# A change to a kernel

A Trainium2 kernel in Tile. Each change is traced through the code before it is run; then its result is given, and at the end why.

## The inputs

From the reference program:

~~~python
D_MODEL = 1024
BATCH = 1
SEQ = 1024
DEPTH = 2
GRID_W = 64
CTX_LEN = 256
HEAD_DIM = 64
N_GROUPS = 4
GROUP_W = D_MODEL // N_GROUPS
HEADS_A = GROUP_W // HEAD_DIM
KV_A = HEADS_A // 2
HEADS_B = GROUP_W // HEAD_DIM
KV_B = HEADS_B // 2
D_HYENA = GROUP_W
D_FNET = GROUP_W
FNET_GROUP_DIM = 64
FNET_GROUPS = D_FNET // FNET_GROUP_DIM
WINDOW = 128
BLOCK = 128
ROPE_THETA = 10000.0
HYENA_BANDS = 8
HYENA_EMB = 2 * HYENA_BANDS + 1
HYENA_HIDDEN = 64
HYENA_FAST_DECAY = 0.3
HYENA_SLOW_DECAY = 1.5
HYENA_TARGET = 1e-2
D_FF = ((8 * D_MODEL // 3 + 63) // 64) * 64
PROJ_SIZES = (HEADS_A * HEAD_DIM, KV_A * HEAD_DIM, KV_A * HEAD_DIM,
              HEADS_B * HEAD_DIM, KV_B * HEAD_DIM, KV_B * HEAD_DIM,
              3 * D_HYENA, D_FNET)
D_PROJ = sum(PROJ_SIZES)
DEEPNORM_ALPHA = (2 * DEPTH) ** 0.25
DEEPNORM_BETA = (8 * DEPTH) ** -0.25
LN_EPS = 1e-6
NEG_INF = -1e30
kernel_name = "hybrid_dit_parallel_groups"
~~~

The reference program's inputs, by name, type and shape:

~~~text
x: float32 [1, 1024, 1024]
c: float32 [1, 1024]
ctx: float32 [1, 256, 1024]
c_ctx: float32 [1024]
w_ada: float32 [2, 1024, 6144]
b_ada: float32 [2, 6144]
w_in: float32 [2, 1024, 2048]
sink_a: float32 [2, 4]
q_norm_g: float32 [2, 64]
k_norm_g: float32 [2, 64]
hy_conv_w: float32 [2, 3, 768]
hy_conv_b: float32 [2, 768]
hy_f_w1: float32 [2, 17, 64]
hy_f_b1: float32 [2, 64]
hy_f_freq: float32 [2, 64]
hy_f_w2: float32 [2, 64, 64]
hy_f_b2: float32 [2, 64]
hy_f_w3: float32 [2, 64, 512]
hy_skip: float32 [2, 256]
fnet_w: float32 [2, 256, 256]
fnet_b: float32 [2, 256]
out_norm_g: float32 [2, 1024]
w_out: float32 [2, 1024, 1024]
b_out: float32 [2, 1024]
ln1_g: float32 [2, 1024]
ln1_b: float32 [2, 1024]
ffn_w_up: float32 [2, 1024, 5504]
ffn_b_up: float32 [2, 5504]
ffn_conv_w: float32 [2, 3, 5504]
ffn_conv_b: float32 [2, 5504]
ffn_w_down: float32 [2, 2752, 1024]
ffn_b_down: float32 [2, 1024]
ln2_g: float32 [2, 1024]
ln2_b: float32 [2, 1024]
~~~

## The kernel

This version passes the check below. Parts that the changes do not touch are left out, as marked.

~~~python
import math
from contextlib import ExitStack
import numpy as np
import concourse.bass as bass
import concourse.bass_isa as bass_isa
import concourse.tile as tile
from concourse import mybir
from concourse._compat import with_exitstack
FT = mybir.dt.float32
FR = mybir.dt.float32r
F16 = mybir.dt.float16
BF = mybir.dt.bfloat16
I32 = mybir.dt.int32
AF = mybir.ActivationFunctionType
OP = mybir.AluOpType
AX = mybir.AxisListType
PSUM = bass.MemoryType.PSUM
DRAM = bass.MemoryType.DRAM
D = 1024
L = 1024
LC = 256
NX = 8
NCT = 2
NT = NX + NCT
DFF = 2752
NJ = 22
# ... lines 27 to 32 stand in the diff
class Kernel:
    def __init__(self, ctx, tc, a, dbg=None, upto=None):
        self.ctx, self.tc, self.nc, self.a = ctx, tc, tc.nc, a
        self.dbg = dbg or {}
        self.upto = upto
    def pool(self, name, es=None, bufs=1, space=None, side=None):
        kw = {} if space is None else {"space": space}
        if side:
            kw["side"] = side
        if space is not DRAM:
            kw["reuse_waits"] = "tile"
        return (es or self.ctx).enter_context(self.tc.tile_pool(name=name, bufs=bufs, **kw))
# ... lines 45 to 47 left out
    def pow2(self, bound, pool, name, least=2.0 ** -60, top=15):
# ... lines 49 to 52 left out
        nc.vector.tensor_scalar(t[:, 1], t[:, 2], least, 2.0 ** (1 - top), op0=OP.max, op1=OP.mult)
# ... lines 54 to 57 left out
    def split(self, hi, lo, src, scale, hi_eng="act", lo_eng="dve"):
        nc = self.nc
        if hi_eng == "act":
            nc.scalar.activation(hi, src, AF.Copy, scale=scale)
        else:
            nc.vector.tensor_scalar(hi, src, scale, None, op0=OP.mult)
        nc.vector.scalar_tensor_tensor(lo, src, scale, hi, op0=OP.mult, op1=OP.subtract)
    def consts(self):
# ... lines 66 to 69 left out
        self.identh = p.tile([128, 128], F16, name="identh")
# ... lines 71 to 79 left out
        self.mask = p.tile([128, 2, 128], BF, name="mask")
        nc.vector.tensor_scalar(self.mask, mk, -(2.0 ** 50), None, op0=OP.mult)
        self.bigi = p.tile([128, 128], BF, name="bigi")
        nc.vector.tensor_scalar(self.bigi, self.identf, 2.0 ** 50, None, op0=OP.mult)
        self.dram = self.pool("dram", space=DRAM)
# ... lines 85 to 89 left out
        self.sides = [("left", "right"), ("right", "left")]
# ... lines 91 to 93 left out
    def silu_c(self):
# ... lines 95 to 98 left out
        self.cs = p.tile([128, 8, 32], FT, name="cs")
        nc.vector.memset(self.cs, 0.0)
        for r in range(2):
# ... lines 102 to 108 stand in the diff
            nc.gpsimd.memset(bt, 0.0)
            src = a["b_ada"][l, g * 2048:(g + 1) * 2048].rearrange("(j n) -> j n", j=4)
# ... lines 111 to 117 stand in the diff
                    c = g * 2048 + i * 1024
                    nc.sync.dma_start(w, a["w_ada"][l, kt * 128:(kt + 1) * 128, c:c + 1024])
                    for j in range(2):
                        k = 2 * i + j
                        nc.tensor.matmul(ps[32 * k:32 * k + 32, :], self.cs[:, kt, :], w[:, j * 512:(j + 1) * 512],
                                         start=(kt == 0), stop=(kt == 7))
            row = sp.tile([128, 512], FT, name="adr", bufs=1)
            nc.vector.tensor_add(row, ps, bt)
# ... lines 126 to 132 stand in the diff
                dst = self.mod[l][:, r, g * 16:(g + 1) * 16].rearrange("p (j i) -> p i j", j=4)
                nc.vector.tensor_copy(dst, pt.rearrange("p i (j q) -> p i j q", j=4)[:, :, :, r])
        self.dump(f"mod{l}", self.mod[l])
# ... lines 136 to 145 left out
    def normed(self, xn, xt, sp, eng="dve"):
# ... lines 147 to 149 left out
        if eng == "dve":
            nc.vector.tensor_scalar(xn, xt, mu, r, op0=OP.subtract, op1=OP.mult)
        else:
            nc.vector.scalar_tensor_tensor(mv[:, 4:5], mu, -1.0, r, op0=OP.mult, op1=OP.mult)
            nc.scalar.activation(xn, xt, AF.Identity, scale=r, bias=mv[:, 4:5])
    def h_vectors(self, l, half):
        nc, sp = self.nc, self.cp
# ... lines 157 to 172 left out
    def make_h(self, xns, hh, hl, t0, v, r, tp, pp, tag="hps", bufs=2, eng="act"):
        nc = self.nc
        n = len(xns) * 128
        for kt in range(8):
            ps = pp.tile([128, 512], FT, name=tag, bufs=bufs)
            for i, xn in enumerate(xns):
# ... lines 179 to 181 left out
            nc.scalar.activation(hi, ps[:, :n], AF.Identity, scale=s, bias=b)
            tmp = tp.tile([128, 512], FT, name="htmp", bufs=2)
            if eng == "act":
                nc.scalar.activation(tmp[:, :n], ps[:, :n], AF.Identity, scale=s, bias=b)
            else:
                nc.vector.tensor_scalar(tmp[:, :n], ps[:, :n], s, b, op0=OP.mult, op1=OP.add)
            nc.gpsimd.tensor_tensor(hl[:, kt, t0:t0 + n], tmp[:, :n], hi, op=OP.subtract)
    def begin(self, l):
        self.p1 = ExitStack()
        side = self.sides[l][0]
        hp = self.pool("hp", self.p1, side=side)
        self.H = [hp.tile([128, 8, L + LC], F16, name=n) for n in ("hh", "hl")]
        self.mp = self.pool("mp", self.p1, space=PSUM, side=side)
# ... lines 195 to 201 stand in the diff
            sp = self.pool("ns", es, bufs=4)
            xns = []
            def norm(t):
                xt = tp.tile([128, D], FT, name="xt", bufs=3)
                nc.sync.dma_start(xt, self.src(0, t))
                xn = xp.tile([128, D], FT, name="xn")
                self.normed(xn, xt, sp)
# ... lines 209 to 215 stand in the diff
            for t0, n, r in ((0, 4, 0), (4, 4, 0), (8, 2, 1)):
                self.make_h(xns[t0:t0 + n], *self.H, t0 * 128, self.hv[0], r, tp, self.mp, "zps", 3, "dve")
    def load_w(self, src, width, hl_pool, sp, name, kts=8, tag=None):
        nc = self.nc
        hi = hl_pool.tile([128, kts, width], F16, name=(tag or name) + "h")
        lo = hl_pool.tile([128, kts, width], F16, name=(tag or name) + "l")
# ... lines 222 to 225 left out
        for i in range(n):
# ... lines 227 to 229 left out
            raws.append(raw)
# ... lines 231 to 238 left out
        for i in range(n):
            s = slice(i * per, (i + 1) * per)
# ... lines 241 to 243 left out
    def run(self, out):
        for l in range(2):
            self.l = l
            self.p2 = ExitStack()
# ... lines 248 to 254 stand in the diff
            self.ffn(l, out)
            if self.upto == l:
                self.p1.close()
                return
    def project(self, l):
        nc, a = self.nc, self.a
        A, B = self.sides[l]
        nt = NT if l == 0 else NX
        self.gain_vectors(l)
        d = self.dram
        self.qkv = [{n: d.tile([128] + s, F16, name=f"{n}{ch}{l}") for n, s in
                     (("qT", [4, nt * 128]), ("ql", [4, nt, 64]), ("kT", [2, NT * 128]), ("vh", [2, NT, 65]),
                      ("vl", [2, NT, 64]))} for ch in range(2)]
        self.oTd = [d.tile([128, 8, nt * 128], F16, name=f"oTd{i}{l}") for i in range(2)]
        x0d = d.tile([nt * 128, 256], FT, name=f"x0d{l}")
        self.zfd = [d.tile([128, 2, nt * 128], FT, name=f"zfd{i}{l}") for i in range(2)]
        self.asc = {}
        hh, hl = self.H
        v, hinv, hbound = self.hv
        with ExitStack() as eu:
            u = self.pool("bgu", eu, side=B).tile([128, nt, 256], FT, name="u")
            self.filter_spectrum(l)
            es = self.p1
            wh = self.pool("wh", es, bufs=2, side=A)
            sp = self.pool("ms", es, bufs=2, side=A)
            ef = es.enter_context(ExitStack())
            cp = self.pool("fmc", ef, side=A)
            tp = self.pool("fmt", ef, bufs=2, side=A)
            pp = self.mp
            cw = cp.tile([128, 6, 4], FT, name="cw")
            nc.sync.dma_start(cw, a["k_hycw"][l])
            toks = [(0, 512), (512, 512), (1024, 256)][:3 if nt > NX else 2]
            conv = {}
            def token_major(src, f, dst=None, dst_d=None):
                for t0 in range(0, nt, 4):
                    n = min(4, nt - t0)
                    ps = pp.tile([128, 4, 128], FT, name="ftp", bufs=1)
                    for i in range(n):
                        nc.tensor.transpose(ps[:, i, :], src[:, (t0 + i) * 128:(t0 + i + 1) * 128], self.identf)
                    if dst is not None:
                        nc.scalar.activation(dst[:, t0:t0 + n, f * 128:(f + 1) * 128], ps[:, :n], AF.Copy)
                    else:
                        o = tp.tile([128, 4, 128], FT, name="x0t")
                        nc.scalar.activation(o[:, :n], ps[:, :n], AF.Copy)
                        nc.sync.dma_start(dst_d[t0 * 128:(t0 + n) * 128, f * 128:(f + 1) * 128]
                                          .rearrange("(t p) c -> p t c", p=128), o[:, :n])
            for ch in (6, 5, 4, 7, 2, 3, 0, 1):
# ... lines 302 to 304 left out
                if ch < 4:
                    if ch == 2:
                        ef.close()
                        tp = self.pool("qkv", es, bufs=2, side=A)
                    zb = sp.tile([128, 1], FT, name="zb")
                    nc.vector.scalar_tensor_tensor(zb, self.wmax, 1024.0, hbound, op0=OP.mult, op1=OP.mult)
                    self.qkv_chunk(l, ch, hh, hl, whi, wlo, sc, zb, tp)
                    continue
                for g in range(2):
                    f = (ch - 4) * 2 + g
                    fs = slice(g * 128, (g + 1) * 128)
                    if ch < 7:
                        zs = cp.tile([128, nt * 128], FT, name="zs", bufs=2)
                    for t0, n in toks:
                        c = slice(t0, t0 + n)
                        ps = pp.tile([128, 512], FT, name="zps", bufs=3)
                        self.mm3(ps[:, :n], whi[:, :, fs], wlo[:, :, fs], hh[:, :, c], hl[:, :, c])
                        if ch == 7:
                            zh = tp.tile([128, 512], FR, name="zfh", bufs=1)[:, :n]
                            zl = tp.tile([128, 512], FR, name="zfl", bufs=1)[:, :n]
                            nc.scalar.activation(zh, ps[:, :n], AF.Copy, scale=sc)
                            nc.vector.scalar_tensor_tensor(zl, ps[:, :n], sc, zh.bitcast(FT),
                                                           op0=OP.mult, op1=OP.subtract)
                            nc.sync.dma_start(self.zfd[0][:, g, c], zh.bitcast(FT))
                            nc.sync.dma_start(self.zfd[1][:, g, c], zl.bitcast(FT))
                        else:
                            nc.scalar.activation(zs[:, c], ps[:, :n], AF.Copy, scale=sc)
                    if ch == 7:
                        continue
                    cv = cp.tile([128, nt * 128], FT, name="cv" if ch == 6 else "cx", bufs=2 if ch == 6 else 1)
                    conv[f] = cv
                    nc.scalar.activation(cv, zs, AF.Identity, scale=cw[:, f, 1:2], bias=cw[:, f, 3:4])
                    for t0, n in ((0, L), (L, LC))[:2 if nt > NX else 1]:
# ... lines 338 to 345 left out
                    elif ch == 4:
                        token_major(cv, g, dst_d=x0d)
            self.scores_scale(l)
            with self.tc.high_priority(offset=100000):
                self.hyena(l, u, x0d)
        with self.tc.high_priority(offset=100000):
            self.fnet(l)
        self.p1.close()
    def mm3(self, ps, ah, al, bh, bl, first=True, last=True):
        nc = self.nc
        n = ah.shape[1]
        for kt in range(n):
            nc.tensor.matmul(ps, ah[:, kt], bh[:, kt], start=first and kt == 0, stop=False)
            nc.tensor.matmul(ps, ah[:, kt], bl[:, kt], start=False, stop=False)
            nc.tensor.matmul(ps, al[:, kt], bh[:, kt], start=False, stop=last and kt == n - 1)
    def qkv_chunk(self, l, ch, hh, hl, whi, wlo, sc, zb, tp):
        nc, a = self.nc, self.a
        g, kv = ch // 2, ch % 2
        p, dst, pp = self.cp, self.qkv[g], self.mp
        n = 2 if kv else 4
        w = n * 64
        nq = NT if l == 0 or kv else NX
# ... lines 368 to 377 left out
        S, self.asc[ch] = self.pow2(b, p, "s" + i, least=1.0, top=10)
        if kv:
            Sv, self.asc[ch + 4] = self.pow2(zb, p, "sv" + i, top=15)
        for t0 in range(0, nq, 4):
            m = min(4, nq - t0)
            blk = slice(t0 * 128, (t0 + m) * 128)
            T4 = tp.tile([128, n, 512], F16, name="T4")
            if kv:
                vh4 = tp.tile([128, 2, 4, 65], F16, name="vh4")
                vl4 = tp.tile([128, 2, 4, 64], F16, name="vl4")
                nc.gpsimd.memset(vh4[:, :, :, 64:65], 1.0)
            else:
                ql4 = tp.tile([128, 4, 4, 64], F16, name="ql4")
            for t in range(t0, t0 + m, 2):
                ps = pp.tile([128, 2, 256], FT, name="zps", bufs=3)
                for j in range(2):
                    c = slice((t + j) * 128, (t + j + 1) * 128)
                    self.mm3(ps[:, j], hh[:, :, c], hl[:, :, c], whi, wlo)
                z = tp.tile([128, 2, 256], FT, name="zt")
                nc.scalar.activation(z, ps, AF.Copy, scale=sc)
# ... lines 398 to 408 left out
                if t < NX:
# ... lines 410 to 423 left out
                pt = pp.tile([128, 2 * n, 128], F16, name="tps", bufs=1)
                for j in range(2):
                    s = src[:, j].rearrange("p (h e) -> p h e", e=64)
                    o = t - t0 + j
                    D2 = tp.tile([128, 4, 2, 64], F16, name="D2")[:, :n]
                    if kv:
                        nc.scalar.activation(D2[:, :, 0], s, AF.Copy, scale=S)
                        nc.vector.scalar_tensor_tensor(D2[:, :, 1], s, S, D2[:, :, 0], op0=OP.mult, op1=OP.subtract)
                        vv = z[:, j, 128:256].rearrange("p (h e) -> p h e", h=2)
                        self.split(vh4[:, :, o, 0:64], vl4[:, :, o], vv, Sv)
                    else:
                        nc.scalar.activation(D2, s[:, :, None, :].to_broadcast([128, 4, 2, 64]), AF.Copy, scale=S)
                        nc.vector.scalar_tensor_tensor(ql4[:, :, o], s, S, D2[:, :, 0], op0=OP.mult, op1=OP.subtract)
                    for h in range(n):
                        nc.tensor.transpose(pt[:, 2 * h + j], D2[:, h].rearrange("p a e -> p (a e)"), self.identh)
                nc.scalar.activation(T4[:, :, (t - t0) * 128:(t - t0 + 2) * 128],
                                     pt.rearrange("p (h j) d -> p h (j d)", h=n), AF.Copy)
            nc.sync.dma_start(dst["kT" if kv else "qT"][:, :, blk], T4[:, :, :m * 128])
            if kv:
                nc.sync.dma_start(dst["vh"][:, :, t0:t0 + m], vh4[:, :, :m])
                nc.sync.dma_start(dst["vl"][:, :, t0:t0 + m], vl4[:, :, :m])
            else:
                nc.sync.dma_start(dst["ql"][:, :, t0:t0 + m], ql4[:, :, :m])
    def scores_scale(self, l):
        nc, a, p = self.nc, self.a, self.cp
        self.al = []
        for g in range(2):
            al = p.tile([128, 4], FT, name=f"al{g}{l}")
            nc.vector.tensor_mul(al[:, 0:1], self.asc[2 * g], self.asc[2 * g + 1])
            nc.vector.tensor_scalar(al[:, 0:1], al[:, 0:1], 0.125, None, op0=OP.mult)
            nc.vector.reciprocal(al[:, 1:2], al[:, 0:1])
            nc.vector.tensor_scalar(al[:, 2:3], al[:, 1:2], 7.0, None, op0=OP.mult)
            self.al.append(al)
        self.sink = p.tile([128, 4], FT, name=f"sink{l}")
        nc.sync.dma_start(self.sink, bcast(a["sink_a"][l]))
        nc.vector.tensor_scalar(self.sink, self.sink, self.al[0][:, 1:2], None, op0=OP.mult)
    def attend(self, l):
        nc = self.nc
        A, B = self.sides[l]
        with ExitStack() as es:
            tp = self.pool("atm", es, bufs=2, side=A)
            pt = self.pool("atp", es, space=PSUM, side=A)
            rest = [(0, 1), (0, 2), (1, 0), (1, 1), (1, 2)] if l == 0 else []
            self.att_main(l, tp, pt, rest)
            self.p2.close()
            self.h2e = ExitStack()
            nt = NT if l == 0 else NX
            h2 = self.pool("h2p", self.h2e, side=B)
            self.H2 = [h2.tile([128, 8, nt * 128], F16, name=n) for n in ("h2h", "h2l")]
            self.woe = ExitStack()
            self.load_wo(l, self.pool("wo", self.woe, side=B))
    def att_main(self, l, tp, pt, rest):
        nc, a = self.nc, self.a
        nq = NT if l == 0 else NX
        tgroups = ((0, 8), (8, 2))[:2 if nq > NX else 1]
        blocks = ((0, 4), (4, 4), (8, 2))[:3 if nq > NX else 2]
        units = {}
        og = {}
        def unit(ch, kv):
            s, d = {}, self.qkv[ch]
            for n, shape in (("qT", [128, 2, nq * 128]), ("kT", [128, NT * 128]), ("k2", [128, NT * 128]),
                             ("qlT", [128, 2, nq * 128]), ("ql", [128, 2, nq, 66]), ("vh", [128, NT, 65]),
                             ("vl", [128, NT, 64])):
                s[n] = tp.tile(shape, F16, name=n)
            hs = slice(2 * kv, 2 * kv + 2)
            nc.sync.dma_start(s["qT"], d["qT"][:, hs])
            nc.sync.dma_start(s["kT"], d["kT"][:, kv])
            nc.sync.dma_start(s["ql"][:, :, :, 0:64], d["ql"][:, hs])
            nc.sync.dma_start(s["k2"][0:64], d["kT"][0:64, kv])
            nc.gpsimd.memset(s["k2"][64:66], 8.0)
            nc.gpsimd.memset(s["k2"][64:65], 2.0 ** 15)
            nc.sync.dma_start(s["vh"], d["vh"][:, kv])
            nc.sync.dma_start(s["vl"], d["vl"][:, kv])
            s["es"] = tp.tile([128, nq, 2], FT, name="es")
            return s
        def top(ch, h):
            if h % 2 == 0:
                units[ch, h // 2] = unit(ch, h // 2)
            s, al, sink = units[ch, h // 2], self.al[ch], self.sink
            qT, kT, ql, qlT = s["qT"], s["kT"], s["ql"], s["qlT"]
            j = h % 2
            M = tp.tile([128, nq, 3], FT, name="M")
            nc.gpsimd.memset(M, -3e38)
            for t in range(nq):
                qb = qT[:, j, t * 128:(t + 1) * 128]
                if t >= NX:
                    parts = [(8, 10)]
                elif ch == 0:
                    parts = [(max(t - 1, 0), min(t + 2, NX)), (8, 10)]
# ... lines 513 to 519 stand in the diff
                    nc.tensor.matmul(ps[:, :n], qb, kT[:, k0 * 128:k1 * 128], start=True, stop=not masks,
                                     skip_group_check=bool(masks))
                    for b, m in masks:
                        nc.tensor.matmul(ps[:, (b - k0) * 128:(b - k0 + 1) * 128], self.bigi, self.mask[:, m],
                                         start=False, stop=True, skip_group_check=True)
                    nc.vector.tensor_reduce(M[:, t, i:i + 1], ps[:, :n], axis=AX.X, op=OP.max)
            m = tp.tile([128, 3, nq], FT, name="mm")
            nc.vector.tensor_reduce(m[:, 0], M, axis=AX.X, op=OP.max)
            if ch == 0:
                nc.vector.tensor_scalar(m[:, 0], m[:, 0], sink[:, h:h + 1], None, op0=OP.max)
            nc.vector.tensor_scalar(m[:, 1], m[:, 0], al[:, 2:3], None, op0=OP.subtract)
            nc.vector.tensor_scalar(ql[:, j, :, 64], m[:, 1], -(2.0 ** -15), None, op0=OP.mult)
            nc.vector.scalar_tensor_tensor(m[:, 2], ql[:, j, :, 64], 2.0 ** 15, m[:, 1], op0=OP.mult, op1=OP.add)
            nc.vector.tensor_scalar(ql[:, j, :, 65], m[:, 2], -0.125, None, op0=OP.mult)
            if ch == 0:
                nc.vector.tensor_scalar(m[:, 0], ql[:, j, :, 64], 2.0 ** 15, sink[:, h:h + 1],
                                        op0=OP.mult, op1=OP.add)
# ... lines 537 to 591 stand in the diff
                nc.vector.reciprocal(d, d)
            else:
                nc.vector.reciprocal(d, po[:, :nb, 64])
            nc.vector.tensor_scalar(d, d, self.asc[2 * ch + 5], None, op0=OP.mult)
            if h == 0 and b0 == 0:
                og[ch] = tp.tile([128, nq, 256], FT, name="og", bufs=1)
# ... lines 598 to 621 stand in the diff
        gn = p.tile([128, 8], FT, name=f"gn{l}")
        nc.sync.dma_start(gn, a["k_ong"][l])
        b = p.tile([128, 2], FT, name=f"gnb{l}")
        nc.vector.tensor_reduce(b[:, 0:1], gn, axis=AX.X, op=OP.max, apply_absolute_value=True)
        nc.vector.tensor_scalar(b[:, 0:1], b[:, 0:1], 16.0, None, op0=OP.mult)
        self.allmax(b[:, 1:2], b[:, 0:1])
# ... lines 628 to 634 stand in the diff
            st = tp.tile([128, 6], FT, name="gst", bufs=2)
            nc.vector.bn_stats(st, o[:, t0 + t])
            nc.vector.bn_aggr(mv[:, t], st)
        ms = tp.tile([128, 2, 4], FT, name="gms", bufs=2)[:, :, :n]
        nc.vector.tensor_mul(ms[:, 0], mv[:, :, 0], mv[:, :, 0])
        nc.vector.scalar_tensor_tensor(ms[:, 0], ms[:, 0], EPS, mv[:, :, 1], op0=OP.add, op1=OP.add)
        nc.gpsimd.tensor_tensor(ms[:, 1], ms[:, 0], self.mhalf[:, :n], op=OP.pow)
        whole = hl is not None
        if not whole:
            hl = tp.tile([128, 2, 2, 512], F16, name="fin", bufs=2)
# ... lines 645 to 651 stand in the diff
                c0, c1, na = (0, L, NX) if t0 < NX else (L, L + LC, NCT)
                s0 = t0 if t0 < NX else t0 - NX
                dst = [hl[:, x, i, c0:c1].rearrange("p (d c) -> p c d", c=na)[:, s0:s0 + n] for x in range(2)]
            else:
                dst = [hl[:, x, i, :n * 128].rearrange("p (c d) -> p c d", c=n) for x in range(2)]
            gs = self.gn[:, 2 * g + i:2 * g + i + 1]
            nc.scalar.activation(dst[0], ps[:, :n], AF.Copy, scale=gs)
            nc.vector.scalar_tensor_tensor(dst[1], ps[:, :n], gs, dst[0], op0=OP.mult, op1=OP.subtract)
        if not whole:
            for x in range(2):
                nc.sync.dma_start(self.oTd[x][:, 2 * g:2 * g + 2, t0 * 128:(t0 + n) * 128], hl[:, x, :, :n * 128])
# ... lines 663 to 669 left out
    def load_wo(self, l, p):
        nc, a = self.nc, self.a
        self.wo = []
        for i in range(2):
# ... lines 674 to 676 left out
            self.wo.append((whi, wlo, sc))
    def out_proj(self, l):
        nc, a = self.nc, self.a
        A, B = self.sides[l]
        nt = NT if l == 0 else NX
        with ExitStack() as es:
            cp = self.pool("oc", es, side=A)
            sp = self.pool("os", es, bufs=4, side=A)
            tp = self.pool("ot", es, bufs=2, side=A)
            xp = self.pool("ox", es, bufs=5, side=A)
            pp = self.pool("opp", es, bufs=2, space=PSUM, side=A)
# ... lines 688 to 690 left out
            for r, g in enumerate(gate):
                t = cp.tile([128, D], FT, name=f"rgb{r}")
                nc.gpsimd.tensor_tensor(t, g, bt, op=OP.mult)
                gb.append(t)
# ... lines 695 to 700 left out
            for t0, n, r in ((0, 4, 0), (4, 4, 0), (8, 2, 1))[:3 if nt > NX else 2]:
                oh, ol = (tp.tile([128, 8, 512], F16, name=f"oT{i}") for i in range(2))
                for x, o in enumerate((oh, ol)):
                    nc.sync.dma_start(o[:, :, :n * 128], self.oTd[x][:, :, t0 * 128:(t0 + n) * 128])
                xns = []
                for t in range(n):
                    ps = pp.tile([128, 1024], FT, name="ops")
                    c = slice(t * 128, (t + 1) * 128)
# ... lines 709 to 722 left out
                    xns.append(xn)
                self.make_h(xns, *self.H2, t0 * 128, v, r, tp, pp)
        self.woe.close()
    def src(self, l, t):
        a = self.a
        if l == 0:
            return a["x"][t * 128:(t + 1) * 128] if t < NX else a["ctx"][(t - NX) * 128:(t - NX + 1) * 128]
        return self.xd[1][t * 128:(t + 1) * 128]
    def ffn(self, l, out):
        nc, a = self.nc, self.a
        A, B = self.sides[l]
        nt = NT if l == 0 else NX
        nn = nt * 128
        hh, hl = self.H2
        groups = [[21]] + [list(range(i, i + GRP)) for i in range(0, 21, GRP)]
        with ExitStack() as es:
            fp = self.pool("fa", es, side=A)
            acc = fp.tile([128, nt, D], FT, name="acc")
# ... lines 741 to 745 left out
            sp = self.pool("fs", es, bufs=4, side=A)
            gp = self.pool("fg", es, bufs=1, side=A)
            wd = self.pool("fwd", es, bufs=1, side=A)
            dp = self.pool("fdp", es, bufs=2, space=PSUM, side=A)
            eup = es.enter_context(ExitStack())
            wh = self.pool("fwh", eup, bufs=3, side=A)
            tp = self.pool("ft", eup, bufs=3, side=A)
            g3 = self.pool("fg3", eup, bufs=4, side=A)
            pp = self.pool("fp", eup, bufs=2, space=PSUM, side=A)
# ... lines 755 to 761 left out
            def up(col, src, early=False):
# ... lines 763 to 766 left out
                parts = [(pp.tile([128, 1024], FT, name="ux"), 0, L)]
                if nt > NX:
                    parts.append((pp.tile([128, 512], FT, name="uc"), L, LC))
                runs = [(ps[:, o:o + min(512, n)], t0 + o, min(512, n)) for ps, t0, n in parts for o in range(0, n, 512)]
                for rs in ([[r] for r in runs] if early else [runs]):
                    for kt in range(8):
                        for w, h, first, last in ((whi, hh, kt == 0, False), (whi, hl, False, False),
# ... lines 774 to 777 left out
                for ps, t0, n in parts:
                    d = u[:, t0:t0 + n]
                    nc.scalar.activation(d, ps[:, :n], AF.Identity, scale=ws[:, 1:2], bias=cb[:, col:col + 1])
# ... lines 781 to 787 left out
            def down(t, ps, half, grp, gh, gl, w):
                c = slice(t * 128, (t + 1) * 128)
                hc = slice(half * 512, (half + 1) * 512)
                for i, j in enumerate(grp):
# ... lines 792 to 796 left out
            for gi, grp in enumerate(groups):
# ... lines 798 to 900 left out
        tp = self.pool("hft", es, bufs=1, side=self.sides[self.l][1])
# ... lines 902 to 930 left out
                ps = pp.tile([128, 512], FT, name="bg")
# ... lines 932 to 949 left out
            ps = pp.tile([128, 512], FT, name="bg")[:, :256]
# ... lines 951 to 963 left out
        nc.gpsimd.tensor_tensor(lo, raw, hi.bitcast(FT), op=OP.subtract)
        return hi, lo
    def dft16(self, e, o, tp, eng=None):
# ... lines 967 to 978 left out
        V = new()
        tt(V[:, 0], w[:, 0], w[:, 1], add, eng)
        yield 0, V
        V = new()
        tt(V[:, 0], w[:, 0], w[:, 1], sub, eng)
        yield 8, V
        V = new()
# ... lines 986 to 991 left out
        V = new()
# ... lines 993 to 995 left out
        V = new()
# ... lines 997 to 1009 left out
        H = tp.tile([128, 2, 256], FT, name="dG")
# ... lines 1011 to 1014 left out
        for i, (u, v) in enumerate(((1, 7), (3, 5))):
            V = new()
# ... lines 1017 to 1019 left out
            V = new()
# ... lines 1021 to 1023 left out
    def rot(self, F, x, y, c1, c3, tp, flip=False):
        nc = self.nc
        t = tp.tile([128, 2, 256], FT, name="rt")
        nc.scalar.activation(t[:, 0], y, AF.Copy, scale=c3)
        nc.vector.scalar_tensor_tensor(F[:, 0], x, c1, t[:, 0], op0=OP.mult, op1=OP.add)
        nc.scalar.activation(t[:, 1], x if flip else y, AF.Copy, scale=c3 if flip else c1)
        if flip:
            nc.vector.scalar_tensor_tensor(F[:, 1], y, c1, t[:, 1], op0=OP.mult, op1=OP.subtract)
        else:
            nc.vector.scalar_tensor_tensor(F[:, 1], x, c3, t[:, 1], op0=OP.mult, op1=OP.subtract)
    def dft4(self, e, o, tp, eng=None):
        for c, op in ((0, OP.add), (2, OP.subtract)):
            V = tp.tile([128, 2, 256], FT, name="V", bufs=2)
            self.tt(V[:, 0], e[:, 0], e[:, 1], op, eng)
            yield c, V
        V = tp.tile([128, 2, 256], FT, name="V", bufs=2)
# ... lines 1040 to 1042 left out
    def fwd(self, v, real, M, sp, ps):
# ... lines 1044 to 1047 left out
        if real:
            nc.scalar.activation(hi[:, 1], v[:, 0], AF.Copy)
# ... lines 1050 to 1056 left out
        nc.scalar.activation(hi[:, 1:3], v, AF.Copy)
        nc.scalar.activation(hi[:, 0], v[:, 1], AF.Copy, scale=-1.0)
        nc.vector.tensor_sub(lo[:, 1:3], v, hi[:, 1:3].bitcast(FT))
        nc.scalar.activation(lo[:, 0], lo[:, 2].bitcast(FT), AF.Copy, scale=-1.0)
        n = 0
        for i, r in ((0, slice(1, 3)), (1, slice(0, 2))):
# ... lines 1063 to 1075 left out
    def filter_spectrum(self, l):
        nc, a = self.nc, self.a
        add, sub = OP.add, OP.subtract
        seqs = self.seqs[l]
        with ExitStack() as es:
            pp = self.bgp
            kp = self.pool("flk", es, side=self.sides[self.l][1])
            for s, na, c0, d0 in seqs:
                KN = kp.tile([128, na, 256], FT, name="KN")
                with ExitStack() as e2:
                    self.hyena_filter(l, na, c0, d0, KN, e2, pp)
                self.dump(f"kn{s}_{l}", KN)
                h = na // 2
                with ExitStack() as e2:
                    tp = self.pool("flt", e2, side=self.sides[self.l][1])
# ... lines 1091 to 1093 left out
                    for c, V in (self.dft16 if na == 16 else self.dft4)(KN, o, tp):
                        real = c in (0, h)
                        m = self.fft_matrix(tp, "M", a["k_mf"], c * (8 // h))
                        ps = pp.tile([128, 512], FT, name="bg")
                        self.fwd(V, real, m, tp, ps)
                        kf = tp.tile([128, 512], FT, name="kf", bufs=2)
                        nc.scalar.activation(kf, ps, AF.Copy, scale=(1.0 if real else 2.0) / (128 * na))
                        nc.sync.dma_start(self.KF[l, s][:, c], kf)
    def hyena(self, l, oc, x0d):
        nc, a = self.nc, self.a
        add, sub, mul = OP.add, OP.subtract, OP.mult
        tt = self.tt
        pp = self.bgp
        with ExitStack() as es:
            tp = self.pool("hyt", es, side=self.sides[self.l][1])
            for s, na, _, _ in self.seqs[l]:
                h = na // 2
                t0 = 0 if s == "x" else NX
                u = oc[:, t0:t0 + h]
                Q = tp.tile([128, h + 1, 2, 256], FT, name="Q")
                for c, V in (self.dft16 if na == 16 else self.dft4)(u, u, tp):
# ... lines 1115 to 1117 left out
                    ps = pp.tile([128, 2, 256], FT, name="bg")
# ... lines 1119 to 1129 left out
                    nc.scalar.activation(hi[:, 0:2], P, AF.Copy)
                    tt(lo[:, 0:2], P, hi[:, 0:2].bitcast(FT), sub)
                    if not real:
                        nc.scalar.activation(hi[:, 2], P[:, 0], AF.Copy, scale=-1.0)
                        nc.scalar.activation(lo[:, 2], lo[:, 0].bitcast(FT), AF.Copy, scale=-1.0)
                    qs = pp.tile([128, 2, 256], FT, name="bg")
                    self.inv(hi, lo, real, T, qs.rearrange("p a b -> p (a b)"))
                    n = 1 if real else 2
                    nc.scalar.activation(Q[:, c, :n], qs[:, :n], AF.Copy)
                y = oc[:, t0:t0 + h]
# ... lines 1140 to 1147 left out
                for i in range(0, h, 4):
                    n = min(4, h - i)
                    x0 = tp.tile([128, 4, 256], FT, name="ds")
                    nc.sync.dma_start(x0[:, :n], x0d[(t0 + i) * 128:(t0 + i + n) * 128].rearrange("(t p) c -> p t c", p=128))
# ... lines 1152 to 1158 stand in the diff
        add, sub, mul = OP.add, OP.subtract, OP.mult
        tt, st = self.tt, nc.vector.scalar_tensor_tensor
        R, I = Q[:, :, 0], Q[:, :, 1]
# ... lines 1162 to 1178 left out
        nc.scalar.activation(x[:, 1], F[:, 0], AF.Copy, scale=r)
        nc.scalar.activation(x[:, 3], F[:, 1], AF.Copy, scale=-r)
# ... lines 1181 to 1184 left out
        for i, (u, v) in enumerate(((1, 7), (3, 5))):
# ... lines 1186 to 1214 left out
    def fnet(self, l):
        nc, a = self.nc, self.a
        add, sub, mul = OP.add, OP.subtract, OP.mult
        tt, st = self.tt, nc.vector.scalar_tensor_tensor
        r = math.sqrt(0.5)
        nt = NT if l == 0 else NX
        pp = self.bgp
        with ExitStack() as es:
            wp = self.pool("fnw", es, side=self.sides[self.l][1])
# ... lines 1224 to 1232 left out
            for kt in range(2):
                ps = pp.tile([128, 512], FT, name="bg")
                for g in range(2):
                    h = slice(64 * g, 64 * g + 64)
                    for i in range(2):
                        nc.tensor.matmul(ps[h, i * 256:(i + 1) * 256], dc[h, i], fw[h, kt], start=True, stop=True)
                nc.scalar.activation(wh[:, kt], ps, AF.Copy)
                nc.vector.tensor_sub(wl[:, kt], ps, wh[:, kt].bitcast(FT))
            zfh = wp.tile([128, 2, nt * 128], FR, name="f1")
            zfl = wp.tile([128, 2, nt * 128], FR, name="f2")
            nc.sync.dma_start(zfh.bitcast(FT), self.zfd[0])
            nc.sync.dma_start(zfl.bitcast(FT), self.zfd[1])
            Y = wp.tile([128, nt, 2, 256], FT, name="Y")
            for t in range(nt):
                ps = pp.tile([128, 512], FT, name="bg")
                c = slice(t * 128, (t + 1) * 128)
# ... lines 1249 to 1253 left out
                nc.scalar.activation(Y[:, t].rearrange("p a b -> p (a b)"), ps, AF.Copy)
            od = wp.tile([128, nt, 256], FT, name="f1")
# ... lines 1256 to 1258 left out
            def slot(V, c, t0, na):
                hi = tp.tile([128, 2, 256], FR, name="fvh", bufs=2)
                lo = tp.tile([128, 2, 256], FR, name="fvl", bufs=2)
                nc.scalar.activation(hi, V, AF.Copy)
                tt(lo, V, hi.bitcast(FT), sub)
                MH, ML = self.fft_matrix(tp, "M", a["k_mn"], c * (8 // na))
                ps = pp.tile([128, 512], FT, name="bg")[:, :256]
# ... lines 1266 to 1270 left out
                st(od[:, t0 + c], ps, 1.0 / math.sqrt(na * 128 * 64), fb, op0=mul, op1=add)
            if nt > NX:
                for c, op in ((0, add), (1, sub)):
                    V = new()
                    tt(V, Y[:, 8], Y[:, 9], op)
                    slot(V, c, NX, NCT)
# ... lines 1277 to 1279 left out
            A, B, X, T = Z[:, 4:6], Z[:, 6:8], Z[:, 0:2], Z[:, 2:4]
            def quad(c0, c2, c4, c6):
                for c, op in ((c0, add), (c4, sub)):
                    V = new()
                    tt(V, A[:, 0], A[:, 1], op)
                    slot(V, c, 0, NX)
                for c, o1, o2 in ((c2, sub, add), (c6, add, sub)):
                    V = new()
                    tt(V[:, 0], B[:, 0, 0], B[:, 1, 1], o1)
                    tt(V[:, 1], B[:, 0, 1], B[:, 1, 0], o2)
                    slot(V, c, 0, NX)
# ... lines 1291 to 1296 left out
            nc.scalar.activation(T[:, 0], X[:, 0], AF.Copy, scale=r)
            nc.scalar.activation(T[:, 1, 0], X[:, 1, 1], AF.Copy, scale=-r)
            nc.scalar.activation(T[:, 1, 1], X[:, 1, 0], AF.Copy, scale=r)
# ... lines 1300 to 1303 left out
            tt(A[:, 1], T[:, 0], T[:, 1], add)
            tt(B[:, 1], T[:, 0], T[:, 1], sub)
            quad(1, 3, 5, 7)
# ... lines 1307 to 1313 stand in the diff
    f = np.float32
    k = {}
    k["k_ident"] = np.eye(128, dtype=f)
# ... lines 1317 to 1328 left out
    ph = (n[:, None, None] * (np.array(cs)[None, :, None] + 16 * n[None, None, :])) % 2048
    m = np.stack([np.cos(2 * np.pi * ph / 2048), -np.sin(2 * np.pi * ph / 2048)], 2)
# ... lines 1331 to 1340 left out
    for n_l in (L, LC):
# ... lines 1342 to 1347 left out
        zs.append(z.reshape(2, n_l, 17))
        e = np.exp((-tn[:, None] * deltas[None, :]).astype(np.float64)).astype(f)
        e[n_l] = 0.0
        dec.append(e.reshape(-1, 128, 256).transpose(1, 0, 2))
# ... lines 1352 to 1401 left out
~~~

## The check

Each version is built for the chip and then run in the instruction-level simulator with its race detector on. The run must end, and the outputs must be finite and agree with the reference within bounds. A version can fail by a data race, a semaphore race, a deadlock, NaN or inf, wrong values, a read of memory that it has not written, or a refusal by the build. The simulator fills memory that was never written with NaN and refuses most reads of bytes that still belong to an earlier tile. Tile gives a tile its slot at its first write; tiles of one tag take their slots in the order in which the code first writes them, while other ready work may be reordered; a deadlock over slots is found when the kernel is built.

## Change 1, to the kernel above

~~~diff
--- before.py
+++ after.py
@@ -27,6 +27,8 @@
 ALPHA = 4.0 ** 0.25
 EPS = 1e-6
 GRP = 3
+RING = 10
+DEPTH = 4
 PI2 = (6.28125, 0.0019350051879882812, 3.0199159819566527e-07)
 def bcast(ap, n=128):
     return bass.AP(tensor=ap.tensor, offset=ap.offset, ap=[[0, n]] + [list(d) for d in ap.ap])
@@ -102,7 +104,7 @@
             nc.scalar.activation(self.cs[:, :, r], cr[:, r], AF.Silu)
         self.mod = [p.tile([128, 2, 48], FT, name=f"mod{l}") for l in range(2)]
         self.modd = [self.dram.tile([2, 6 * D], FT, name=f"modd{l}") for l in range(2)]
-    def adaln(self, l, groups, sp):
+    def adaln(self, l, groups, sp, pp, tag):
         nc, a = self.nc, self.a
         for g in groups:
             bt = sp.tile([128, 512], FT, name="adb", bufs=1)
@@ -111,7 +113,7 @@
             for j in range(4):
                 for r in range(2):
                     nc.sync.dma_start(bt[32 * j + r:32 * j + r + 1, :], src[j:j + 1, :])
-            ps = self.bgp.tile([128, 512], FT, name="bg")
+            ps = pp.tile([128, 512], FT, name=tag)
             for kt in range(8):
                 for i in range(2):
                     w = self.raw(None)
@@ -126,7 +128,7 @@
             for j in range(4):
                 nc.sync.dma_start(self.modd[l][:, g * 2048 + j * 512:g * 2048 + (j + 1) * 512],
                                   row[32 * j:32 * j + 2, :])
-            pt = self.bgp.tile([128, 4, 128], FT, name="bg")
+            pt = pp.tile([128, 4, 128], FT, name=tag)
             for i in range(4):
                 nc.tensor.transpose(pt[:, i, :], row[:, i * 128:(i + 1) * 128], self.identf)
             for r in range(2):
@@ -195,7 +197,7 @@
     def start(self):
         nc = self.nc
         self.begin(0)
-        self.bgp = self.pool("bgp", self.p2, bufs=3, space=PSUM, side=self.sides[0][1])
+        self.bgp = self.pool("bgp", self.p2, bufs=2, space=PSUM, side=self.sides[0][1])
         with ExitStack() as es:
             xp = self.pool("nx", es, bufs=NT)
             tp = self.pool("nt", es, bufs=2)
@@ -209,7 +211,7 @@
                 xns.append(xn)
             for t in range(4):
                 norm(t)
-            self.adaln(0, (0,), tp)
+            self.adaln(0, (0,), tp, self.bgp, "bg")
             self.hv = self.h_vectors(0, 0)
             for t in range(4, NT):
                 norm(t)
@@ -248,7 +250,7 @@
             if l == 0:
                 self.start()
             else:
-                self.bgp = self.pool("bgp", self.p2, bufs=3, space=PSUM, side=self.sides[l][1])
+                self.bgp = self.pool("bgp", self.p2, bufs=2, space=PSUM, side=self.sides[l][1])
             self.project(l)
             self.attend(l)
             self.out_proj(l)
@@ -513,7 +515,7 @@
                 else:
                     parts = [(0, 4), (4, 8), (8, 10)]
                 for i, (k0, k1) in enumerate(parts):
-                    ps = pt.tile([128, 512], FT, name="mps", bufs=2)
+                    ps = pt.tile([128, 512], FT, name="mps", bufs=1)
                     n = (k1 - k0) * 128
                     masks = [(b, m) for b, m in ((t - 1, 1), (t + 1, 0)) if 0 <= b < NX] \
                         if ch == 0 and t < NX and i == 0 else []
@@ -537,55 +539,54 @@
                 nc.vector.scalar_tensor_tensor(m[:, 0], ql[:, j, :, 65], 8.0, m[:, 0], op0=OP.mult, op1=OP.add)
                 nc.scalar.activation(s["es"][:, :, j], m[:, 0], AF.Exp, scale=al[:, 0:1])
             for t0, n in tgroups:
-                ps = self.bgp.tile([128, 8, 128], F16, name="bg")
+                ps = pt.tile([128, 8, 128], F16, name="po", bufs=2)
                 for i in range(n):
                     nc.tensor.transpose(ps[:66, i], ql[:, j, t0 + i, :], self.identh)
                 nc.scalar.activation(qlT[0:66, j, t0 * 128:(t0 + n) * 128], ps[:66, :n].rearrange("p a b -> p (a b)"),
                                      AF.Copy)
-        def scores(ch, h, b0):
+        def keys_of(ch, b0):
+            if b0 == 8:
+                return [(8, 8, 10), (9, 8, 10)]
+            if ch == 1:
+                return [(k, b0, b0 + 4) for k in range(NT)]
+            return [(k, max(b0, k - 1), min(b0 + 4, k + 2)) for k in range(max(0, b0 - 1), min(NX, b0 + 5))] + \
+                [(8, b0, b0 + 4), (9, b0, b0 + 4)]
+        def scores(ch, h, b0, i, k, q0, q1):
             s, j = units[ch, h // 2], h % 2
-            if b0 == 8:
-                keys = [(8, 8, 10), (9, 8, 10)]
-            elif ch == 0:
-                keys = [(k, max(b0, k - 1), min(b0 + 4, k + 2)) for k in range(max(0, b0 - 1), min(NX, b0 + 5))]
-                keys += [(8, b0, b0 + 4), (9, b0, b0 + 4)]
+            ph = tp.tile([128, 512], F16, name="ph", bufs=RING)
+            pl = tp.tile([128, 512], F16, name="pl", bufs=RING)
+            ps = pt.tile([128, 512], FT, name="sps", bufs=2)
+            c = slice((q0 - b0) * 128, (q1 - b0) * 128)
+            masks = [(b, m) for b, m in ((k - 1, 1), (k + 1, 0)) if q0 <= b < q1] if ch == 0 and k < NX else []
+            kb = slice(k * 128, (k + 1) * 128)
+            qs = slice(q0 * 128, q1 * 128)
+            nc.tensor.matmul(ps[:, c], s["kT"][:, kb], s["qT"][:, j, qs], start=True, stop=False,
+                             skip_group_check=bool(masks))
+            nc.tensor.matmul(ps[:, c], s["k2"][0:66, kb], s["qlT"][0:66, j, qs], start=False,
+                             stop=not masks, skip_group_check=bool(masks))
+            for b, m in masks:
+                nc.tensor.matmul(ps[:, (b - b0) * 128:(b - b0 + 1) * 128], self.bigi, self.mask[:, m],
+                                 start=False, stop=True, skip_group_check=True)
+            p32 = tp.tile([128, 512], FT, name="p32", bufs=3)[:, c]
+            nc.scalar.activation(p32, ps[:, c], AF.Exp, scale=self.al[ch][:, 0:1])
+            if i % 2:
+                nc.scalar.activation(ph[:, c], p32, AF.Copy)
             else:
-                keys = [(k, b0, b0 + 4) for k in range(NT)]
-            slot = {}
-            for i, (k, q0, q1) in enumerate(keys):
-                ph = tp.tile([128, 512], F16, name="ph", bufs=19)
-                pl = tp.tile([128, 512], F16, name="pl", bufs=19)
-                slot[k] = (ph, pl, q0, q1)
-                ps = pt.tile([128, 512], FT, name="sps", bufs=2)
-                c = slice((q0 - b0) * 128, (q1 - b0) * 128)
-                masks = [(b, m) for b, m in ((k - 1, 1), (k + 1, 0)) if q0 <= b < q1] if ch == 0 and k < NX else []
-                kb = slice(k * 128, (k + 1) * 128)
-                qs = slice(q0 * 128, q1 * 128)
-                nc.tensor.matmul(ps[:, c], s["kT"][:, kb], s["qT"][:, j, qs], start=True, stop=False,
-                                 skip_group_check=bool(masks))
-                nc.tensor.matmul(ps[:, c], s["k2"][0:66, kb], s["qlT"][0:66, j, qs], start=False,
-                                 stop=not masks, skip_group_check=bool(masks))
-                for b, m in masks:
-                    nc.tensor.matmul(ps[:, (b - b0) * 128:(b - b0 + 1) * 128], self.bigi, self.mask[:, m],
-                                     start=False, stop=True, skip_group_check=True)
-                p32 = tp.tile([128, 512], FT, name="p32", bufs=3)[:, c]
-                nc.scalar.activation(p32, ps[:, c], AF.Exp, scale=self.al[ch][:, 0:1])
-                if i % 2:
-                    nc.scalar.activation(ph[:, c], p32, AF.Copy)
-                else:
-                    nc.vector.tensor_copy(ph[:, c], p32)
-                (nc.vector if i % 4 == 3 else nc.gpsimd).tensor_tensor(pl[:, c], p32, ph[:, c], op=OP.subtract)
-            return slot
-        def output(ch, h, b0, nb, slot):
+                nc.vector.tensor_copy(ph[:, c], p32)
+            (nc.vector if i % 4 == 3 else nc.gpsimd).tensor_tensor(pl[:, c], p32, ph[:, c], op=OP.subtract)
+            return ph, pl
+        def output(po, ch, h, b0, nb, keys, i, ph, pl):
             s = units[ch, h // 2]
-            po = pt.tile([128, 4, 128], FT, name="po", bufs=1)
-            for b in range(nb):
-                ks = [k for k in slot if slot[k][2] <= b0 + b < slot[k][3]]
-                for n, k in enumerate(ks):
-                    ph, pl = (x[:, b * 128:(b + 1) * 128] for x in slot[k][:2])
-                    nc.tensor.matmul(po[:, b, 0:65], ph, s["vh"][:, k, :], start=(n == 0), stop=False)
-                    nc.tensor.matmul(po[:, b, 0:64], ph, s["vl"][:, k, :], start=False, stop=False)
-                    nc.tensor.matmul(po[:, b, 0:65], pl, s["vh"][:, k, :], start=False, stop=(n == len(ks) - 1))
+            k, q0, q1 = keys[i]
+            for b in range(q0 - b0, q1 - b0):
+                ks = [x for x, y, z in keys if y <= b0 + b < z]
+                f, e = k == ks[0], k == ks[-1]
+                x, y = ph[:, b * 128:(b + 1) * 128], pl[:, b * 128:(b + 1) * 128]
+                nc.tensor.matmul(po[:, b, 0:65], x, s["vh"][:, k, :], start=f, stop=False, skip_group_check=True)
+                nc.tensor.matmul(po[:, b, 0:64], x, s["vl"][:, k, :], start=False, stop=False, skip_group_check=True)
+                nc.tensor.matmul(po[:, b, 0:65], y, s["vh"][:, k, :], start=False, stop=e, skip_group_check=True)
+        def done(po, ch, h, b0, nb):
+            s = units[ch, h // 2]
             d = tp.tile([128, 4], FT, name="den")[:, :nb]
             if ch == 0:
                 nc.vector.tensor_add(d, po[:, :nb, 64], s["es"][:, b0:b0 + nb, h % 2])
@@ -598,24 +599,34 @@
             nc.vector.tensor_mul(og[ch][:, b0:b0 + nb, h * 64:(h + 1) * 64], po[:, :nb, 0:64],
                                  d[:, :, None].to_broadcast([128, nb, 64]))
             if h == 3:
-                self.finish(l, ch, og[ch], b0, nb, tp)
+                self.finish(l, ch, og[ch], b0, nb, tp, pt, "po")
                 if b0 + nb == nq:
                     self.dump(f"og{ch}_{l}", og[ch])
         jobs = [(ch, h) for ch in (1, 0) for h in range(4)]
         top(*jobs[0])
-        pend = None
-        for i, (ch, h) in enumerate(jobs):
-            if i + 1 < len(jobs):
-                top(*jobs[i + 1])
+        queue = []
+        def drain(n):
+            while len(queue) > n:
+                blk, i, ph, pl = queue.pop(0)
+                ch, h, b0, nb, keys = blk[1:]
+                if i == 0:
+                    blk[0] = pt.tile([128, 4, 128], FT, name="po", bufs=2)
+                output(*blk, i, ph, pl)
+                if i == len(keys) - 1:
+                    done(*blk[:5])
+        for n, (ch, h) in enumerate(jobs):
+            if n + 1 < len(jobs):
+                top(*jobs[n + 1])
             if rest:
-                self.adaln(rest[0][0], (rest[0][1],), tp)
+                self.adaln(rest[0][0], (rest[0][1],), tp, pt, "ada")
                 rest = rest[1:]
             for b0, nb in blocks:
-                slot = scores(ch, h, b0)
-                if pend:
-                    output(*pend)
-                pend = (ch, h, b0, nb, slot)
-        output(*pend)
+                keys = keys_of(ch, b0)
+                blk = [None, ch, h, b0, nb, keys]
+                for i, (k, q0, q1) in enumerate(keys):
+                    queue.append((blk, i) + scores(ch, h, b0, i, k, q0, q1))
+                    drain(DEPTH)
+        drain(0)
     def gain_vectors(self, l):
         nc, a = self.nc, self.a
         p = self.cp
@@ -628,7 +639,7 @@
         S, self.oinv = self.pow2(b[:, 1:2], p, f"gnp{l}")
         nc.vector.tensor_scalar(gn, gn, S, None, op0=OP.mult)
         self.gn = gn
-    def finish(self, l, g, o, t0, n, tp, hl=None):
+    def finish(self, l, g, o, t0, n, tp, pp, tag, hl=None):
         nc = self.nc
         mv = tp.tile([128, 4, 2], FT, name="gmv", bufs=2)[:, :n]
         for t in range(n):
@@ -645,7 +656,7 @@
         for t in range(n):
             nc.vector.tensor_scalar(o[:, t0 + t], o[:, t0 + t], ms[:, 1, t:t + 1], None, op0=OP.mult)
         for i in range(2):
-            ps = self.bgp.tile([128, 4, 128], FT, name="bg")
+            ps = pp.tile([128, 4, 128], FT, name=tag, bufs=2)
             for t in range(n):
                 nc.tensor.transpose(ps[:, t], o[:, t0 + t, i * 128:(i + 1) * 128], self.identf)
             if whole:
@@ -1152,7 +1163,7 @@
                     tt(y[:, i:i + n], y[:, i:i + n], x0[:, :n], mul, nc.gpsimd)
             self.dump(f"oc_{l}", oc)
             for t0 in range(0, NT if l == 0 else NX, 4):
-                self.finish(l, 2, oc, t0, min(4, (NT if l == 0 else NX) - t0), tp)
+                self.finish(l, 2, oc, t0, min(4, (NT if l == 0 else NX) - t0), tp, pp, "bg")
     def idft16(self, y, Q, tp, eng=None):
         nc = self.nc
         r, c1, c3 = math.sqrt(0.5), math.cos(math.pi / 8), math.cos(3 * math.pi / 8)
@@ -1307,7 +1318,7 @@
             self.dump(f"od_{l}", od)
             hl = tp.tile([128, 2, 2, nt * 128], F16, name="fin", bufs=1)
             for t0 in range(0, nt, 4):
-                self.finish(l, 3, od, t0, min(4, nt - t0), tp, hl)
+                self.finish(l, 3, od, t0, min(4, nt - t0), tp, pp, "bg", hl)
             for x in range(2):
                 nc.sync.dma_start(self.oTd[x][:, 6:8], hl[:, x])
 def host_consts():
~~~

### Trace

1. The hunks, in order.
 - Constants `RING = 10` and `DEPTH = 4` are added at module level.
 - `adaln` takes `pp, tag`; its two PSUM tiles `ps` and `pt` use that pool and tag.
 - `bgp` goes from 3 to 2 buffers in `start` and in `run`; the call in `start` passes `self.bgp, "bg"`.
 - `mps` goes from 2 buffers to 1.
 - In `top`, the `qlT` transposes move from `bg` to `po` (bufs=2).
 - `scores` handles one key tile per call; `ph` and `pl` rings shrink from 19 to 10; key lists move to `keys_of`.
 - `output` handles one key tile for all its query blocks, in a `po` tile supplied by the caller; the tail moves to `done`.
 - `drain` and `queue` replace `pend`; `adaln` uses tag `ada` of `pt`.
 - `finish` takes `pp, tag`, and its three callers follow.

2. PSUM bank count. In `project`, `mp` holds `zps` 3, `ftp` 1 and `tps` 1, and `bgp` holds 2: 7 of 8 banks. In `att_main`, `pt` holds `mps` 1, `sps` 2, `po` 2 and `ada` 1 (pool default), plus `bgp` 2: 8 of 8. Each of these tiles is 2 KiB per partition: `[128, 8, 128]` F16 is 2048 bytes, and `[128, 4, 128]` FT is 2048 bytes. The space fits. SBUF shrinks: 18 fewer tiles of 1 KiB per partition.

3. Names and arguments. `blk = [None, ch, h, b0, nb, keys]`, so `output(*blk, i, ph, pl)` fills `po, ch, h, b0, nb, keys, i, ph, pl`, and `done(*blk[:5])` fills `po, ch, h, b0, nb`. `scores` returns a pair, and `(blk, i) + scores(...)` gives the four fields that `drain` unpacks. `hl` in the fnet call is the ninth positional argument of `finish`, after `pp, "bg"`. These all match.

4. `ada` with one buffer: does `pt` wait for ever on `ps`? `ps` is read by `nc.vector.tensor_add(row, ps, bt)`, and the transposes into `pt` read `row`, so the first release precedes the second first write. `pt` is then released by the `tensor_copy` into `dst`. This closes.

5. `mps` with one buffer: each tile is written by matmuls and read by one `tensor_reduce` before the next. It only costs overlap.

6. The `ph` and `pl` ring. After each `scores`, `drain(4)` leaves four entries. At most five pairs are awaiting output in code order, against 10 slots. No pair waits for a later pair. This closes.

7. `po` with two slots: can it deadlock? Take l = 0, ch = 1. The blocks have 10, 10 and 2 keys. At the end of the third block the queue holds the last two keys of block (4,4) and both keys of (8,2). Only the `po` of block (4,4) is open. `top` then writes a `po` tile for t0 = 0 and another for t0 = 8. The first takes the other slot and is freed by its `activation` copy into `qlT`; the second can take that slot. The open block's outstanding matmuls need only `ph` and `pl` already produced, so it can finish as well. At its end `done` reads `po` in the `tensor_mul` into `og` before `finish` asks for its own `po` tile. No cycle appears.

8. Unit slots. `units[0,0]` is allocated by `top(*jobs[4])` during job 3 and needs the slot of `units[1,0]`. The last output of `units[1,0]` (h = 1) is drained inside job 2. This closes, and `es`, `vh` and `vl` follow the same lifetime.

9. Operands of `output`. `po` is FT in PSUM, written by TensorE from F16 SBUF operands. Columns 0:65 and 0:64 of each 128-column block lie in one bank. These are legal. Every key's query range is written in `ph[:, c]` and `pl[:, c]`, and `output` reads only `range(q0 - b0, q1 - b0)`. No unwritten bytes are read.

10. The accumulation in `po`. Question: the loop order was query block outside, key inside; it is now key outside, query block inside. Do the groups of one bank still run one after another? The lines are:
 `nc.tensor.matmul(po[:, b, 0:65], x, s["vh"][:, k, :], start=f, ..., skip_group_check=True)`
 with `f = k == ks[0]`. All four `b` of the tile share one 2 KiB bank, and each output covers 128 partitions, hence all four quadrants. On the Trainium skill's PSUM page, a matmul that starts a group clears the written-bits of the whole bank on every quadrant it writes, leaving the data, and a later matmul without the start flag overwrites where the bit is clear. The page names this case: two open groups in one bank and quadrant cannot both start this way.

11. Trace for ch = 1, b0 = 0, keys 0 to 9, each with q0..q1 = 0..4.
 - Key 0, b = 0: start clears the bank, writes columns 0:65 and sets their bits; the `vl` and `pl` matmuls add.
 - Key 0, b = 1: start clears the bank again, including the bits of columns 0:65; it writes columns 128:193.
 - Key 0, b = 2 and b = 3: the same. After b = 3, only the bits of columns 384:449 are set.
 - Key 1, b = 0: `start=False`, bits clear, so the `ph`·`vh` product overwrites columns 0:65. Key 0's sum is lost, along with its denominator in column 64. The `vl` and `pl` matmuls then add.
 - Key 1, b = 1 and 2: overwritten the same way. Key 1, b = 3: bits set, adds correctly.
 - Keys 2 to 9: all bits set, all add. Key 9 ends the group.
 Query blocks 0 to 2 thus attend to keys 1 to 9 only; block 3 is right.

12. Trace for ch = 0, b0 = 0. Key 0 covers b = 0 and 1; starting b = 1 clears b = 0. Key 1 covers b = 0, 1, 2: b = 0 overwrites its key-0 sum, b = 1 adds, then b = 2 starts and clears everything. Key 2 covers b = 1, 2, 3: b = 1 overwrites keys 0 and 1, b = 2 adds, and b = 3 starts and clears everything. At key 3, b = 2 overwrites keys 1 and 2; at key 8, b = 0 and 1 overwrite what came earlier. Local keys are lost for most blocks. For b0 = 8, key 8 starts both blocks, so block 8 keeps only key 9.

13. Does the old order have the same trouble? There each `b` ran all its keys before the next `b` started, so a later start cleared bits of a finished group, whose data stays. The new order breaks exactly this. `skip_group_check=True` on all three matmuls takes the group check away, so a refusal is not expected from it.

14. Is the loss finite? Column 64 comes from the same surviving keys as the numerator and is a sum of exponentials; with ch = 0 the `es` term is added. The reciprocal stays finite for ordinary scores. Every PSUM element read was written, so no NaN arises.

15. Size of the error. One of ten key tiles is missing for three of four query blocks in ch = 1, one of two for block 8 (l = 0 only), and more of the window in ch = 0, on every head and layer. Each of these outputs is then renormalised by `finish`, which does not restore the missing keys. The hi/lo split arithmetic aims at near-fp32 accuracy, so this error is far outside rounding.

16. Weighing. Space, slots, names and ring lifetimes close. The interleaved starts in the shared `po` bank are met on the code's own matmul order and silently drop partial sums. The forecast is a run that ends with finite but wrong outputs.

Verdict before the run: it gives wrong values (chance of passing: 3 in 100).

### Result

The version produced NaN or inf.

~~~text
NonfiniteError: den_5558 has 6 nonfinite elements, 1.171875%
~~~

## Trying a fix

Steps 10 to 12 found the fault: interleaved starts erase partial sums. In den_5558, a [128, 4] tile, 6 of 512 elements are 1.171875%. Lost leading keys can leave column 64 zero after F16 rounding, so its reciprocal is likely infinite. One start per bank must precede every block.

~~~diff
--- before.py
+++ after.py
@@ -581,7 +581,7 @@
             for b in range(q0 - b0, q1 - b0):
                 ks = [x for x, y, z in keys if y <= b0 + b < z]
-                f, e = k == ks[0], k == ks[-1]
+                e = k == ks[-1]
                 x, y = ph[:, b * 128:(b + 1) * 128], pl[:, b * 128:(b + 1) * 128]
-                nc.tensor.matmul(po[:, b, 0:65], x, s["vh"][:, k, :], start=f, stop=False, skip_group_check=True)
+                nc.tensor.matmul(po[:, b, 0:65], x, s["vh"][:, k, :], start=False, stop=False, skip_group_check=True)
                 nc.tensor.matmul(po[:, b, 0:64], x, s["vl"][:, k, :], start=False, stop=False, skip_group_check=True)
                 nc.tensor.matmul(po[:, b, 0:65], y, s["vh"][:, k, :], start=False, stop=e, skip_group_check=True)
@@ -605,4 +605,6 @@
         jobs = [(ch, h) for ch in (1, 0) for h in range(4)]
         top(*jobs[0])
+        zero = tp.tile([128, 512], F16, name="zero", bufs=1)
+        nc.gpsimd.memset(zero, 0.0)
         queue = []
         def drain(n):
@@ -612,4 +614,6 @@
                 if i == 0:
                     blk[0] = pt.tile([128, 4, 128], FT, name="po", bufs=2)
+                    nc.tensor.matmul(blk[0].rearrange("p a b -> p (a b)"), zero[:, 0:128], zero,
+                                     start=True, stop=False, skip_group_check=True)
                 output(*blk, i, ph, pl)
                 if i == len(keys) - 1:
~~~

One zero product starts and writes all 512 columns of each `po` tile, so its bits are set and every later product adds, whatever block it serves. The overlap in bytes also orders that start before the additions. The `zero` tile adds 1 KiB per partition where the smaller rings freed 18 KiB, and no PSUM bank is added. What remains is a second fault that the nonfinite values hid, perhaps a race; passing is likely. Chance of passing: 86 in 100.

The patched version passed the check.

The check passes with the zero product added and `start=f` removed. It cures the fault: one start opens each `po` bank and every product adds to written columns. The run does not show which head or block was nonfinite, nor that its sum was zero, which is inferred from the code, and the patched version was not run on a chip. "One start per bank must precede every block" is too strict: the first block's first product could carry the start, if it stays the first of that tile's products in the TensorE queue. Only that queue order would keep it first. The price is one more matmul per `po` tile opened in `drain`, one memset and a tile of 1 KiB per partition.

## Why change 1 failed

The rule comes from the Trainium skill's PSUM page: a starting matmul clears the written-bits of its whole 2 KiB bank on every quadrant it writes, and a later non-starting matmul overwrites where the bit is clear.

The earlier `output` finished each query block before the next started.

By that page, trn2 loses the sums too, with no error raised (not run).

The trace in hindsight. Steps 10 to 13 reached the cause. Step 14 went wrong: "The reciprocal stays finite for ordinary scores", and "no NaN arises" fails in the same case: where `ph` and `pl` are all zero the numerator is zero too, and zero times the infinite reciprocal is NaN. The step assumed that the surviving keys always leave a positive sum.

The printed code argued otherwise. `M` takes its maximum over all key parts, the lost tile included, and `nc.vector.tensor_scalar(al[:, 2:3], al[:, 1:2], 7.0, ...)` sets that maximum at an exponent of 7. `ph` and `pl` are F16, whose rounding to zero begins near 2^-25, an exponent of about -17.3. A row whose surviving keys all lie some 24.3 below the lost maximum therefore sums to zero, and channel 1 has no `es` term to lift it.

The score spread of the inputs is not printed, so that inf was possible could be seen, though not that it was certain. Step 15 ranked the error only as a finite one. Step 16 and the verdict carried the mistake of step 14 on, by forecasting finite but wrong outputs. The counts in steps 11 and 12 hold on recounting.

To carry over. When a loop swap interleaves accumulation groups over disjoint columns of one PSUM bank and quadrant, allow a start only on the first matmul issued there, or on trn2 zero the region first and use no start at all. When lost terms feed a reciprocal after a shift by the full maximum, test whether the remaining sum can be zero.
